# A change to a kernel

A Trainium2 kernel in raw Bass for eight cores. Each change is traced through the code before it is run; then its result is given, and at the end why.

## The inputs

From the reference program:

~~~python
D_MODEL = 1024
BATCH = 16
SEQ = 2048
DEPTH = 2
EPS = 1e-6
POOL_WINDOWS = (2, 4, 8, 16)
POOL_GROUPS = 4
POOL_DH = D_MODEL // 8
POOL_WIDTH = POOL_GROUPS * POOL_DH
CONV_WIDTH = D_MODEL // 2
CONV_K = 3
AB_IN = POOL_WIDTH + 3 * CONV_WIDTH
AB_OUT = POOL_WIDTH + CONV_WIDTH
SGU_CHUNK = 128
SGU_GROUPS = 4
SGU_DH = D_MODEL // 8
SGU_WIDTH = SGU_GROUPS * SGU_DH
SB_HEADS = 8
SB_DH = 64
SB_WIDTH = SB_HEADS * SB_DH
SB_BLOCK = 128
CD_IN = 2 * SGU_WIDTH + 3 * SB_WIDTH
CD_OUT = SGU_WIDTH + SB_WIDTH
D_FF = 4 * D_MODEL
N_AB = (DEPTH + 1) // 2
N_CD = DEPTH // 2
kernel_name = 'hybrid_pool_conv_sgu_stickbreak_trunk'
def setup_inputs(seed: int = 0) -> dict:
    key = jax.random.key(seed)
    ks = jax.random.split(key, 20)
    nrm = jax.random.normal
    f32 = jnp.float32
    res_scale = 1.0 / math.sqrt(2 * DEPTH)
    return {
        'x': nrm(ks[0], (BATCH, SEQ, D_MODEL), f32),
        'mix_norm_g': 1.0 + 0.01 * nrm(ks[1], (DEPTH, D_MODEL), f32),
        'mlp_norm_g': 1.0 + 0.01 * nrm(ks[2], (DEPTH, D_MODEL), f32),
        'ab_w_in': nrm(ks[3], (N_AB, D_MODEL, AB_IN), f32) * D_MODEL ** -0.5,
        'pool_w': nrm(ks[4], (N_AB, POOL_GROUPS, POOL_DH, POOL_DH), f32) * POOL_DH ** -0.5,
        'pool_scale': 1.0 + 0.02 * nrm(ks[5], (N_AB, POOL_GROUPS, POOL_DH), f32),
        'conv_w': nrm(ks[6], (N_AB, CONV_K, CONV_WIDTH), f32) * CONV_K ** -0.5,
        'conv_b': 0.01 * nrm(ks[7], (N_AB, CONV_WIDTH), f32),
        'ab_w_out': nrm(ks[8], (N_AB, AB_OUT, D_MODEL), f32) * AB_OUT ** -0.5 * res_scale,
        'cd_w_in': nrm(ks[9], (N_CD, D_MODEL, CD_IN), f32) * D_MODEL ** -0.5,
        'sgu_norm_g': 1.0 + 0.01 * nrm(ks[10], (N_CD, SGU_WIDTH), f32),
        'sgu_norm_b': 0.01 * nrm(ks[11], (N_CD, SGU_WIDTH), f32),
        'sgu_w': nrm(ks[12], (N_CD, SGU_GROUPS, SGU_CHUNK, SGU_CHUNK), f32) * SGU_CHUNK ** -0.5,
        'sgu_b': 1.0 + 0.01 * nrm(ks[13], (N_CD, SGU_GROUPS, SGU_CHUNK), f32),
        'cd_w_out': nrm(ks[14], (N_CD, CD_OUT, D_MODEL), f32) * CD_OUT ** -0.5 * res_scale,
        'mlp_w1': nrm(ks[15], (DEPTH, D_MODEL, D_FF), f32) * D_MODEL ** -0.5,
        'mlp_w2': nrm(ks[16], (DEPTH, D_FF, D_MODEL), f32) * D_FF ** -0.5 * res_scale,
        'final_norm_g': 1.0 + 0.01 * nrm(ks[17], (D_MODEL,), f32),
    }
~~~

## The kernel

This version passes the check below. Parts that the changes do not touch are left out, as marked.

~~~python
import contextlib
import numpy as np
import concourse.bass as bass
import concourse.mybir as mybir
from concourse.bass_utils import run_bass_kernel_spmd
F32 = mybir.dt.float32
BF16 = mybir.dt.bfloat16
AF = mybir.ActivationFunctionType
ALU = mybir.AluOpType
NCORES = 8
SEQ = 2048
D = 1024
NSEQ = 2
EPS = 1e-6
NEG = -30000.0
# ... lines 16 to 25 stand in the diff
    while i > 0:
        p = (i - 1) // 2
# ... lines 28 to 49 left out
class T:
    __slots__ = ("w", "rs")
    def __init__(self):
        self.w = None
# ... lines 54 to 60 stand in the diff
MARGIN = 0.6
LEAF = 8.0
DMARGIN = 5.0
AMARGIN = 1.5
DMA_FIX = 2.8
DMA_RATE = 0.23
class Sched:
    def __init__(self):
        self.ops = []
    def alias(self, new, old):
        pend = []
        for t in old:
            if t.w is not None:
                pend.append(t.w)
            pend.extend(t.rs)
        pend = list(dict.fromkeys(pend))
        for t in new:
            t.rs = t.rs + pend
# ... lines 79 to 84 stand in the diff
        o.dur = dur
        o.lat = lat
        o.nbytes = nbytes
        o.aset = aset
        o.idx = len(self.ops)
        o.sig = dma is not None
# ... lines 91 to 107 left out
    def order(self):
# ... lines 109 to 135 left out
        ready = {e: [] for e in ENGS}
# ... lines 137 to 141 left out
        aset = None
        out = []
        n = len(ops)
        while len(out) < n:
# ... lines 146 to 175 left out
            for x in o.succ:
                r = end + SEMLAT
# ... lines 178 to 184 stand in the diff
                if x.npend == 0:
                    heap_push(ready[x.eng], (x.ready, x.idx))
        self.seq = out
        return out
    def place_waits(self):
# ... lines 190 to 193 left out
        for o in self.seq:
# ... lines 195 to 217 left out
            o.waits = list(best.values())
# ... lines 219 to 229 left out
    def prepare(self, nc, st, finals):
        esem = {e: st.enter_context(nc.semaphore("s_" + e)) for e in ENGS}
        dsem = {k: st.enter_context(nc.semaphore("d_%d" % i)) for i, k in enumerate(self.dma_keys)}
        def semval(d):
            if d.dma is not None:
                return dsem[d.dma], 16 * d.val
            return esem[d.eng], d.val2
        def run(name, eng):
            for o in self.by[name]:
                for d in o.waits:
# ... lines 240 to 242 left out
                if o.dma is not None:
                    ins.then_inc(dsem[o.dma], 16)
                elif o.sig:
                    ins.then_inc(esem[name], 1)
# ... lines 247 to 255 left out
        self.rs = []
class GOp:
    __slots__ = ("eng", "fn", "waits", "dma", "chan", "val", "sig", "vc", "idx", "val2")
class GSched:
# ... lines 260 to 264 left out
    def alias(self, new_lts, old_lts):
        pend = []
        for t in old_lts:
            if t.w is not None:
                pend.append(t.w)
            pend.extend(t.rs)
        for t in new_lts:
            t.rs = list(t.rs) + pend
    def op(self, eng, fn, reads=(), writes=(), dma_key=None):
        o = GOp()
        o.eng = eng
        o.fn = fn
        o.dma = dma_key is not None
        o.sig = o.dma
# ... lines 279 to 288 left out
        waits = []
        for d in deps:
# ... lines 291 to 294 left out
            waits.append(d)
# ... lines 296 to 300 left out
        for d in waits:
            if d.chan not in best or best[d.chan].val < d.val:
                best[d.chan] = d
        o.waits = list(best.values())
# ... lines 305 to 312 left out
        vc = dict(cur)
        vc[o.chan] = o.val
        o.vc = vc
# ... lines 316 to 322 left out
    def prepare(self, st, final_waits=()):
# ... lines 324 to 333 left out
        esem = {e: st.enter_context(nc.semaphore("gs_" + e)) for e in ENGS}
        dsem = {k: st.enter_context(nc.semaphore("gd_%d" % i)) for i, k in enumerate(dma_keys)}
        def semval(d):
            if d.dma:
                return dsem[d.chan[1]], 16 * d.val
            return esem[d.eng], d.val2
        def run(engname, eng):
            for o in self.ops[engname]:
                for d in o.waits:
# ... lines 343 to 345 left out
                if o.sig:
                    if o.dma:
                        ins.then_inc(dsem[o.chan[1]], 16)
                    else:
                        ins.then_inc(esem[engname], 1)
# ... lines 351 to 389 left out
    wblk = np.ascontiguousarray(np.stack(blocks, 0)).astype(np.float32, copy=False)
    wmov = np.ascontiguousarray(np.stack([_mov(w, 512), _mov(w, 2048)], 0))
# ... lines 392 to 425 left out
    return dict(wblk=wblk, wmov=wmov, cf=cf, cb=cb, sg=sg)
# ... lines 427 to 450 left out
class GeneralBuilder:
# ... lines 452 to 454 left out
        self.S = GSched(nc)
        self.xT, self.wblk, self.wmov, self.cf_d, self.cb_d, self.sg_d, self.oT = dram
# ... lines 457 to 461 left out
        self.blk_next = 0
        self.blk_use = 0
        self.bank_rr = 0
    def sb(self, name, shape, dt, off=None):
# ... lines 466 to 468 left out
        nbytes = n * (4 if dt == F32 else 2)
        nbytes = (nbytes + 31) // 32 * 32
# ... lines 471 to 479 left out
        self.hT, _ = self.sb("hT", [128, 8, SEQ], F32)
        self.xn, _ = self.sb("xn", [128, 8, SEQ], BF16)
        self.mix, _ = self.sb("mix", [128, 8, SEQ], BF16)
        self.wring, _ = self.sb("wring", [128, GRING, 1024], BF16)
        self.cf, _ = self.sb("cfs", [128, 2176], F32)
        self.cb, _ = self.sb("cbs", [128, 1152], BF16)
        self.wmt, _ = self.sb("wmt", [128, 512], BF16)
        self.ms, _ = self.sb("ms", [128, 2, 512], F32)
# ... lines 488 to 506 left out
        self.rt = []
# ... lines 508 to 524 left out
        self.sgst, o = self.sb("sgst", [128, 1024], F32, off=o)
# ... lines 526 to 582 left out
        self.S.alias([t for t in cur if t not in keep], old)
        self.scr_cur = grp
    def bank(self):
        i = self.bank_rr
        self.bank_rr = (self.bank_rr + 1) % 8
        return i
    def bank_ap(self, i):
        return self.ps[i // 2][:, (i % 2) * 512:(i % 2) * 512 + 512]
    def prefetch(self):
        while self.blk_next < self.blk_use + GRING and self.blk_next < self.blk_total:
            gb = self.blk_next
            slot = gb % GRING
            b = gb % NBLK
            self.S.op("pool",
                      (lambda slot, b: (lambda e: e.dma_start(out=self.wring[:, slot, :], in_=self.wblk[b])))(slot, b),
                      writes=[self.L_ring[slot]], dma_key=("ring", slot))
            self.blk_next += 1
# ... lines 600 to 605 left out
    def mm(self, out_ap, pairs, reads, writes, skip=False, first=True, last=True):
# ... lines 607 to 618 left out
        slot, Lr = self.next_block()
# ... lines 620 to 628 left out
        S = self.S
# ... lines 630 to 644 left out
        S = self.S
# ... lines 646 to 692 left out
        S = self.S
        self.rmsnorm(8 + 16 * l)
        self.use_scratch("rt")
        rr = [0]
# ... lines 697 to 715 left out
        S = self.S
# ... lines 717 to 720 left out
        T = SEQ
# ... lines 722 to 803 left out
        S = self.S
# ... lines 805 to 852 left out
            def fn(pe):
                ins = None
                for g in range(4):
                    ins = pe.matmul(self.bank_ap(bj)[:, g * 128:(g + 1) * 128], lhsT=vnb[:, g * 128:(g + 1) * 128],
                                    rhs=self.wmt[:, g * 128:(g + 1) * 128], start=True, stop=True,
                                    skip_group_check=True)
                return ins
# ... lines 860 to 944 left out
        S = self.S
# ... lines 946 to 951 left out
        c0 = max(0, b - 4 * Tq) * 128
# ... lines 953 to 1009 left out
    def build(self, st):
# ... lines 1011 to 1018 left out
        return self.S.prepare(st, final_waits=self.out_ops)
class Builder:
    def __init__(self, wseq=None):
        nc = self.nc = bass.Bass("TRN2", target_bir_lowering=False)
        self.S = Sched()
        self.xT = nc.dram_tensor("xT", [NSEQ, D, SEQ], F32, kind="ExternalInput").ap()
        self.wblk = nc.dram_tensor("wblk", [NBLK, 128, 1024], F32, kind="ExternalInput").ap()
        self.wmov = nc.dram_tensor("wmov", [2, 128, 4096], F32, kind="ExternalInput").ap()
        self.cf_d = nc.dram_tensor("cf", [128, 2176], F32, kind="ExternalInput").ap()
        self.cb_d = nc.dram_tensor("cb", [128, 1152], F32, kind="ExternalInput").ap()
        self.sg_d = nc.dram_tensor("sg", [128, 1024], F32, kind="ExternalInput").ap()
        self.ncf_d = nc.dram_tensor("ncf", [128, 144], F32, kind="ExternalInput").ap()
# ... lines 1031 to 1046 stand in the diff
    def sb(self, name, shape, dt, at=None):
        n = 1
        for s in shape[1:]:
            n *= s
        nbytes = (n * (2 if dt == BF16 else 4) + 31) // 32 * 32
# ... lines 1052 to 1055 left out
        return self.nc.alloc_sbuf_tensor_at(name, list(shape), dt, offset=at), at, at + nbytes
    def alloc(self):
        nc = self.nc
        new = self.sb
        self.h = [new("h%d" % s, [128, 2, 8, 512], F32)[0] for s in range(2)]
        xn = [new("xn%d" % s, [128, 2, 8, 512], BF16) for s in range(2)]
        self.xn = [x[0] for x in xn]
        hid = [new("hid%d" % i, [128, 2, 8, 512], BF16) for i in range(2)]
# ... lines 1064 to 1072 stand in the diff
        self.wmt = new("wmt", [128, 512], BF16)[0]
        self.ones = new("ones", [128, 128], BF16)[0]
# ... lines 1075 to 1083 left out
        at = mx[1][1]
        self.K, _, at = new("K", [128, 4, 1024], BF16, at=at)
        self.V, _, at = new("V", [128, 8, 512], BF16, at=at)
        at = hid[0][1]
        self.XB, _, at = new("XB", [128, 1024], F32, at=at)
        self.PR, _, at = new("PR", [128, 1026], F32, at=at)
        self.Y, _, at = new("Y", [128, 1024], F32, at=at)
        self.PA, _, at = new("PA", [128, 1040], F32, at=at)
        self.X1, _, at = new("X1", [128, 1040], F32, at=at)
        self.X2, _, at = new("X2", [128, 1040], F32, at=at)
# ... lines 1094 to 1100 stand in the diff
        self.stg = [[], []]
        for s in range(2):
            at = xn[s][1]
# ... lines 1104 to 1110 left out
        self.t_h = [[[T() for c in range(8)] for t in range(2)] for s in range(2)]
        self.t_xn = [[[T() for c in range(8)] for t in range(2)] for s in range(2)]
# ... lines 1113 to 1120 stand in the diff
        self.t_pah = [[T() for c in range(4)] for s in range(2)]
        self.t_AT = [T() for i in range(NAT)]
        self.t_st6 = [T() for i in range(8)]
        self.t_K = [[T() for t in range(2)] for a in range(4)]
        self.t_V = [T() for n in range(8)]
# ... lines 1126 to 1131 left out
        self.t_bank = [T() for i in range(8)]
# ... lines 1133 to 1144 left out
    def bank(self, kind):
        l = BANKS[kind]
        i = self.rr.get(kind, 0)
        self.rr[kind] = i + 1
# ... lines 1149 to 1189 stand in the diff
            n = len(pairs)
            for i, (l, r) in enumerate(pairs):
                ins = pe.matmul(out, lhsT=l, rhs=r, start=(i == 0), stop=(i == n - 1),
                                **({"skip_group_check": True} if skip else {}))
            return ins
        return self.S.op("pe", fn, rd=rd, wr=wr, dur=dur)
    def acc(self, out, l, r, start, stop, rd, wr, dur=0.22):
        return self.S.op("pe", lambda e: e.matmul(out, lhsT=l, rhs=r, start=start, stop=stop), rd=rd, wr=wr, dur=dur)
    def act(self, out, in_, func, rd, wr, n, aset=None, **kw):
        return self.S.op("act", lambda e: e.activation(out=out, in_=in_, func=func, **kw), rd=rd, wr=wr,
                         dur=0.17 + n * 0.00083, aset=aset)
    def tt(self, eng, out, a, b, op, rd, wr, dur):
        return self.S.op(eng, lambda e: e.tensor_tensor(out=out, in0=a, in1=b, op=op), rd=rd, wr=wr, dur=dur)
    def stt(self, out, a, sc, b, op0, op1, rd, wr, dur=0.8, eng="dve"):
        return self.S.op(eng, lambda e: e.scalar_tensor_tensor(out=out, in0=a, scalar=sc, in1=b, op0=op0, op1=op1),
                         rd=rd, wr=wr, dur=dur)
    def ts(self, eng, out, a, s1, s2, op0, op1, rd, wr, dur):
        kw = {} if op1 is None else {"op1": op1}
        return self.S.op(eng, lambda e: e.tensor_scalar(out=out, in0=a, scalar1=s1, scalar2=s2, op0=op0, **kw),
# ... lines 1209 to 1229 stand in the diff
        S.op("sp", lambda e: e.dma_start(out=self.cf[:], in_=self.ncf_d), wr=[self.t_cf], dur=0.4, dma="cf", nbytes=73728,
             boost=1000.0)
# ... lines 1232 to 1238 left out
    def setup2(self):
        S = self.S
        S.op("pool", lambda e: e.dma_start(out=self.cb[:, 640:1408], in_=self.ncb_d[:, 640:1408]), rd=[self.t_mx[0][0][0]], wr=[self.t_fm], dur=0.55,
             dma="fm", nbytes=170000)
        S.op("sp", lambda e: e.dma_start(out=self.sgst[:], in_=self.sg_d), rd=[self.t_mx[0][0][0]], wr=[self.t_sg], dur=0.4, dma="sg", nbytes=524288)
# ... lines 1244 to 1249 stand in the diff
        for g in range(4):
            self.stt(self.R[:, g, :], ba[:, g * 128:(g + 1) * 128], self.cf[:, 65 + g:66 + g], self.R[:, g, :],
                     ALU.mult, ALU.add, [self.t_bank[bi], self.t_cf, self.t_R], [self.t_R], 0.35)
    def load_x(self, s, p, tiles=(0, 1), after=()):
# ... lines 1254 to 1259 left out
        S = self.S
        h, xn, th, tx = self.h[s], self.xn[s], self.t_h[s][t], self.t_xn[s][t]
        steps = []
        def squares(q):
            def f():
                r = range(q * 4, q * 4 + 4)
                self.act(xn[:, t, q * 4:q * 4 + 4, :], h[:, t, q * 4:q * 4 + 4, :], AF.Square,
                         [th[c] for c in r], [tx[c] for c in r], 2048)
            return f
        st = {}
# ... lines 1270 to 1311 left out
            def f():
                self.act(xn[:, t, c, :], h[:, t, c, :], AF.Square, [th[c]], [tx[c]], 512)
                if final is not None:
                    self.act(h[:, t, c, :], h[:, t, c, :], AF.Copy, [th[c], self.t_cf], [th[c]], 512,
                             scale=self.cf[:, gcol + c:gcol + c + 1])
# ... lines 1317 to 1320 left out
    def norm(self, s, gcol, final=None):
        return self.norm_tile(s, 0, gcol, final) + self.norm_tile(s, 1, gcol, final)
    def layer0_in(self, s, p, m, tiles=(0, 1), first=True, last=True):
        S = self.S
        mx, tm = self.mx[m], self.t_mx[m]
        xn, tx = self.xn[s], self.t_xn[s]
# ... lines 1327 to 1339 left out
            def f():
                for t in tiles:
                    bi = self.bank("pool")
                    c = (t - t0) * 512
                    self.mms(self.bap(bi), [(self.cb[:, 128 + g * 128:256 + g * 128], pb[:, c:c + 512])],
                             [self.t_cb, self.t_pb], [self.t_bank[bi]], 0.25)
                    self.act(mx[:, t, g, :], self.bap(bi), AF.Copy, [self.t_bank[bi], self.t_cf], [tm[t][g]], 512,
                             scale=cf[:, 40 + g:41 + g])
            return f
        def xb_step(i):
            def f():
                if i == 0:
                    begin()
                def ev(t, bi):
                    c = (t - t0) * 512
                    self.act(XB[:, c:c + 512], self.bap(bi), AF.Copy, [self.t_bank[bi]], [self.t_XB[t - t0]], 512)
                self.proj((0, 4 * i, 0), xn, tx, ev, tiles, fine=fresh and i == 0)
# ... lines 1357 to 1363 left out
                def ev(t, bi):
                    c = (t - t0) * 512
                    self.tt("dve", PR[:, 2 + c:514 + c], self.bap(bi), XB[:, c:c + 512], ALU.mult,
                            [self.t_bank[bi], self.t_XB[t - t0]], [self.t_PR], 0.69)
# ... lines 1368 to 1379 left out
            def f():
                def ev(t, bi):
                    c = (t - t0) * 512
                    self.tt("dve", mx[:, t, 4 + i, :], self.bap(bi), Y[:, c:c + 512], ALU.mult,
                            [self.t_bank[bi], self.t_Y], [tm[t][4 + i]], 0.69)
                self.proj((0, 4 * i + 2, 0), xn, tx, ev, tiles)
                if i > 0:
                    pool_mm(4 - i)()
# ... lines 1388 to 1396 left out
                def ev(t, bi):
                    c = (t - t0) * 512
                    self.act(PA[:, 16 + c:528 + c], self.bap(bi), AF.Copy, [self.t_bank[bi]], [self.t_PA[t - t0]], 512)
# ... lines 1400 to 1423 left out
        steps = []
# ... lines 1425 to 1431 left out
    def resid(self, s, c):
        def ev(t, bi):
            self.tt("dve", self.h[s][:, t, c, :], self.bap(bi), self.h[s][:, t, c, :], ALU.add,
# ... lines 1435 to 1481 stand in the diff
        xn, tx = self.xn[s], self.t_xn[s]
        cf = self.cf
        def mov(which, evac):
            slots = []
            def chunk(n):
# ... lines 1487 to 1502 stand in the diff
            self.cp("dve", self.V[:, n, :], self.bap(bi), [self.t_bank[bi]], [self.t_V[n]], 0.69)
# ... lines 1504 to 1520 left out
            def ev(t, bi):
                self.act(mx[:, t, g, :], self.bap(bi), AF.Gelu, [self.t_bank[bi]], [tm[t][g]], 512, aset="gelu")
# ... lines 1523 to 1528 left out
                def fn(pe):
                    ins = None
                    for n in range(4):
                        ins = pe.matmul(ba[:, n * 128:(n + 1) * 128], lhsT=self.vnb[:, t * 4 + n, g * 128:(g + 1) * 128],
                                        rhs=self.wmt[:, g * 128:(g + 1) * 128], start=True, stop=True, skip_group_check=True)
                    return ins
# ... lines 1535 to 1546 left out
        steps = [begin] + v
# ... lines 1548 to 1555 left out
    def attention(self, s, p):
        S = self.S
        mx, tm = self.mx[0], self.t_mx[0]
        floor = self.cb[:, 640:1408]
        steps = []
        cnt = [0]
# ... lines 1562 to 1567 stand in the diff
            def f():
# ... lines 1569 to 1577 left out
                segs = []
# ... lines 1579 to 1585 stand in the diff
                zb = BANKS["z"]
                zt = [self.t_bank[x] for x in zb]
                def fz(pe):
                    ins = None
                    for lo, hi, src in segs:
                        for hh in range(2):
                            hp = slice(hh * 64, hh * 64 + 64)
# ... lines 1593 to 1599 stand in the diff
                self.act(k2[:, :, c0:384], z2[:, :, c0:384], AF.Sigmoid, zt, [tk], 2 * (384 - c0), aset="sig", scale=-0.125)
# ... lines 1601 to 1627 left out
                vb = [(jj, b) for jj, b in enumerate(blocks) if b >= 0]
                def fv(pe):
                    ins = None
# ... lines 1631 to 1642 stand in the diff
            return f
        steps.append(begin)
        for a in range(4):
            for t in range(2):
                for qb in range(4):
# ... lines 1648 to 1665 stand in the diff
                done += 1
        for g in side[done:]:
            g()
    def program(self):
        self.setup()
        for p in range(2):
# ... lines 1672 to 1682 left out
            m1, l1 = self.layer0_in(1, p, 1)
            self.weave(m1[:8] + self.out_proj(0, 0, 0), [])
            self.weave(m1[8:], self.norm(0, 8))
# ... lines 1686 to 1710 stand in the diff
                self.weave(d1, self.norm_tile(1, 0, 32, final=0) + [lambda: self.load_x(1, 1, (0,))])
# ... lines 1712 to 1717 left out
        S = self.S
# ... lines 1719 to 1723 left out
        bi = self.bank("n")
        self.mms(self.bap(bi)[:, 0:1], [(self.ones[:], self.fl3[:, 0:1])], [t3, self.t_ones], [self.t_bank[bi]], 0.1)
        self.flag_op = self.cp("dve", self.fl4[:, 0:1], self.bap(bi)[:, 0:1], [self.t_bank[bi]], [t4], 0.1)
        self.flag_op.sig = True
    def build(self):
        nc = self.nc
        S = self.S
        S.order()
        S.place_waits()
        with contextlib.ExitStack() as st:
            run, wait_for = S.prepare(nc, st, self.finals)
            gbar = st.enter_context(nc.semaphore("gbar"))
# ... lines 1736 to 1784 left out
~~~

## The check

Each version is built for the chip and then run in the instruction-level simulator with its race detector on. The run must end, and the outputs must be finite and agree with the reference within bounds. A version can fail by a data race, a semaphore race, a deadlock, NaN or inf, wrong values, a read of memory that it has not written, or a refusal by the build. The simulator fills memory that was never written with NaN and refuses most reads of bytes that still belong to an earlier tile.

## Change 1, to the kernel above

~~~diff
--- before.py
+++ after.py
@@ -16,10 +16,11 @@
 ENGS = ("pe", "act", "dve", "pool", "sp")
 NBLK = 172
 GRING = 5
-RING = 8
+RING = 12
 NAT = 5
+OUTS = True
 MM8 = 1.735
-BANKS = {"g": (0, 1, 2, 3), "z": (4, 5), "pv": (6,), "n": (7,), "pool": (4, 5)}
+BANKS = {"g": (0, 1, 2, 3), "z": (4, 5), "pv": (6,), "n": (7,), "pool": (4, 5), "u": (0, 1, 2, 3), "d": (0, 1, 2, 3)}
 def heap_push(h, x):
     h.append(x)
     i = len(h) - 1
@@ -54,7 +55,7 @@
         self.rs = []
 class Op:
     __slots__ = ("eng", "fn", "deps", "dma", "dur", "lat", "nbytes", "idx", "late", "start", "end",
-                 "sig", "chan", "val", "val2", "vc", "waits", "succ", "npend", "ready", "aset", "boost")
+                 "sig", "chan", "val", "val2", "vc", "waits", "succ", "npend", "ready", "aset", "boost", "tight")
 SEMLAT = 0.12
 SLACK = 0.3
 STRETCH = 1.3
@@ -79,6 +80,7 @@
     def op(self, eng, fn, rd=(), wr=(), dur=0.1, dma=None, nbytes=0, lat=0.0, aset=None, boost=0.0):
         o = Op()
         o.boost = boost
+        o.tight = False
         o.eng = eng
         o.fn = fn
         o.dma = dma
@@ -178,7 +180,7 @@
                 if o.dma is not None and x.dma is None and o.eng == "sp":
                     r += DMARGIN if o.lat == 0.0 else AMARGIN
                 if x.eng == "pe":
-                    r = end if e == "pe" else r + MARGIN
+                    r = end if e == "pe" else (r if x.tight else r + MARGIN)
                 if r > x.ready:
                     x.ready = r
                 x.npend -= 1
@@ -1031,16 +1033,25 @@
         self.bsb_d = nc.dram_tensor("bsb", [128, 512], F32, kind="ExternalInput").ap()
         self.ncb_d = nc.dram_tensor("ncb", [128, 1408], F32, kind="ExternalInput").ap()
         self.wsc = nc.dram_tensor("wsc", [NBLK + 8, 128, 1024], BF16, kind="Internal").ap()
+        self.wcm = nc.dram_tensor("wcm", [NBLK // 2, 128, 3584], BF16, kind="Internal").ap()
+        self.kvd = nc.dram_tensor("kvd", [2, 128, 2048], BF16, kind="Internal").ap()
         self.t_wsc = {}
+        self.t_wcm = {}
+        self.t_kvd = [[T(), T()], [T(), T()]]
         self.oT = nc.dram_tensor("oT", [NSEQ, D, SEQ], F32, kind="ExternalOutput").ap()
         self.ps = [nc.alloc_psum_tensor("ps%d" % i, [128, 1024], F32) for i in range(4)]
         self.off = 16512
         self.lim = 229344
         self.recording = wseq is None
         self.wseq = [] if wseq is None else wseq
-        self.blk_next = 0
-        self.blk_use = 0
-        self.blk_free = 0
+        self.seq_next = 0
+        self.seq_use = 0
+        self.pos_next = 0
+        self.pos_use = 0
+        self.pos_free = 0
+        self.used = set()
+        self.ncmb = 0
+        self.wgt = {}
         self.rr = {}
         self.finals = []
         self.alloc()
@@ -1064,9 +1075,10 @@
         self.hid = [x[0] for x in hid]
         mx = [new("mix%d" % i, [128, 2, 8, 512], BF16) for i in range(2)]
         self.mx = [x[0] for x in mx]
-        self.ring = new("ring", [128, RING, 1024], BF16)[0]
-        self.Kh = [new("Kh%d" % s, [128, 4, 256], BF16)[0] for s in range(2)]
-        self.Vh = [new("Vh%d" % s, [128, 2, 512], BF16)[0] for s in range(2)]
+        self.ring = new("ring", [128, RING, 512], BF16)[0]
+        self.TT, tt_at, _ = new("TT", [128, 3, 4, 512], BF16)
+        self.Kh = new("Kh", [128, 4, 256], BF16)[0]
+        self.Vh = new("Vh", [128, 2, 512], BF16)[0]
         self.cf = new("cfs", [128, 144], F32)[0]
         self.R = new("R", [128, 4, 128], F32)[0]
         self.cb = new("cbs", [128, 1408], BF16)[0]
@@ -1094,7 +1106,7 @@
         self.pb, _, at = new("pb", [128, 1024], BF16, at=at)
         assert at <= hid[1][2]
         self.vnb = new("vnb", [128, 8, 512], BF16, at=hid[1][1])[0]
-        self.sgst = new("sgst", [128, 1024], F32)[0]
+        self.sgst = new("sgst", [128, 1024], F32, at=tt_at)[0]
         self.keep = [[None, None], [None, None]]
         self.C = [[None, None], [None, None]]
         self.A = [[None, None], [None, None]]
@@ -1113,8 +1125,9 @@
         self.t_hid = [[[T() for c in range(8)] for t in range(2)] for i in range(2)]
         self.t_mx = [[[T() for c in range(8)] for t in range(2)] for i in range(2)]
         self.t_ring = [T() for i in range(RING)]
-        self.t_Kh = [T(), T()]
-        self.t_Vh = [T(), T()]
+        self.t_TT = [[T(), T()] for i in range(3)]
+        self.t_Kh = T()
+        self.t_Vh = T()
         self.t_cf, self.t_R, self.t_cb, self.t_wmt, self.t_fl, self.t_sg, self.t_ones, self.t_fm = T(), T(), T(), T(), T(), T(), T(), T()
         self.t_ms = [T(), T()]
         self.t_prh = [[T() for c in range(4)] for s in range(2)]
@@ -1149,41 +1162,81 @@
         return l[i % len(l)]
     def bap(self, i):
         return self.ps[i // 2][:, (i % 2) * 512:(i % 2) * 512 + 512]
+    def size(self, key):
+        return 2 if key[0] < 2 else (4 if key[2] == 0 else 3)
+    def runs(self, pos, n):
+        i = pos % RING
+        if i + n <= RING:
+            return [(i, 0, n)]
+        return [(i, 0, RING - i), (0, RING - i, n)]
+    def load(self, key, pos, n):
+        kind, b, j = key
+        S = self.S
+        cast = False
+        rd = []
+        if kind == 2:
+            src = self.wcm[b // 2][:, j * 2048:j * 2048 + n * 512]
+            rd = self.t_wcm[b][j]
+        elif key in self.t_wsc:
+            src = self.wsc[b if kind == 0 else NBLK + 4 * b + j]
+            rd = [self.t_wsc[key]]
+        else:
+            cast = True
+            src = self.wblk[b] if kind == 0 else self.wmov[b][:, j * 1024:(j + 1) * 1024]
+            if self.seq_next < 4:
+                rd = [self.t_h[0][0][3]]
+            elif self.pos_next < RING:
+                rd = [self.t_h[0][1][3]]
+        for i, a, e in self.runs(pos, n):
+            w = e - a
+            out = self.ring[:, i:i + w, :].rearrange("p a b -> p (a b)")
+            S.op("pool", (lambda out, sr: (lambda eng: eng.dma_start(out=out, in_=sr)))(out, src[:, a * 512:e * 512]),
+                 rd=rd, wr=[self.t_ring[x] for x in range(i, i + w)], dur=0.55, dma=("ring", i),
+                 nbytes=w * (115000 if cast else 75000))
+        if cast and self.keep_std(key) and self.seq_next >= 16:
+            t = self.t_wsc[key] = T()
+            dst = self.wsc[b if kind == 0 else NBLK + 4 * b + j]
+            for i, a, e in self.runs(pos, n):
+                self.store_ring(dst[:, a * 512:e * 512], i, e - a, t)
+    def store_ring(self, dst, i, w, t):
+        src = self.ring[:, i:i + w, :].rearrange("p a b -> p (a b)")
+        self.S.op("sp", lambda eng: eng.dma_start(out=dst, in_=src), rd=[self.t_ring[x] for x in range(i, i + w)], wr=[t],
+                  dur=0.4, dma=("wst", i), nbytes=w * 75000)
+    def is_cmb(self, b):
+        return (OUTS and (16 <= b < 24 or 100 <= b < 108)) or (24 <= b < 88 and (b - 24) % 16 >= 8) or (b >= 108 and (b - 108) % 16 >= 8)
+    def keep_std(self, key):
+        return key[0] == 1 or not self.is_cmb(key[1]) or key[1] >= 108 + 56
     def prefetch(self):
-        while not self.recording and self.blk_next < len(self.wseq) and self.blk_next < self.blk_free + RING:
-            slot = self.blk_next % RING
-            key = self.wseq[self.blk_next]
-            kind, b, j = key
-            gate = []
-            if self.blk_next < RING:
-                gate = [self.t_h[0][0][3]] if self.blk_next < 4 else [self.t_h[0][1][3]]
-            row = b if kind == 0 else NBLK + 4 * b + j
-            if key in self.t_wsc:
-                self.S.op("pool", (lambda slot, src: (lambda e: e.dma_start(out=self.ring[:, slot, :], in_=src)))(
-                    slot, self.wsc[row]), rd=[self.t_wsc[key]], wr=[self.t_ring[slot]], dur=0.55, dma=("ring", slot),
-                    nbytes=150000)
-            else:
-                src = self.wblk[b] if kind == 0 else self.wmov[b][:, j * 1024:(j + 1) * 1024]
-                self.S.op("pool", (lambda slot, src: (lambda e: e.dma_start(out=self.ring[:, slot, :], in_=src)))(slot, src),
-                          rd=gate, wr=[self.t_ring[slot]], dur=0.55, dma=("ring", slot), nbytes=230000)
-                if self.blk_next < 16:
-                    self.blk_next += 1
-                    continue
-                t = self.t_wsc[key] = T()
-                self.S.op("sp", (lambda slot, dst: (lambda e: e.dma_start(out=dst, in_=self.ring[:, slot, :])))(
-                    slot, self.wsc[row]), rd=[self.t_ring[slot]], wr=[t], dur=0.4, dma=("wst", slot), nbytes=150000)
-            self.blk_next += 1
+        while not self.recording and self.seq_next < len(self.wseq):
+            key = self.wseq[self.seq_next]
+            n = self.size(key)
+            if self.pos_next + n > self.pos_free + RING:
+                break
+            self.load(key, self.pos_next, n)
+            self.seq_next += 1
+            self.pos_next += n
     def take(self, key):
         if self.recording:
             self.wseq.append(key)
         self.prefetch()
-        assert self.wseq[self.blk_use] == key
-        slot = self.blk_use % RING
-        self.blk_use += 1
-        return slot
-    def release(self):
-        self.blk_free = self.blk_use
+        assert self.wseq[self.seq_use] == key
+        self.seq_use += 1
+        n = self.size(key)
+        pos = list(range(self.pos_use, self.pos_use + n))
+        self.pos_use += n
+        return pos
+    def release(self, pos):
+        self.used.update(pos)
+        while self.pos_free in self.used:
+            self.used.discard(self.pos_free)
+            self.pos_free += 1
         self.prefetch()
+    def rs(self, p):
+        return self.ring[:, p % RING, :]
+    def rt(self, p):
+        return self.t_ring[p % RING]
+    def wk(self, pos, k):
+        return self.ring[:, pos[k // 4] % RING, (k % 4) * 128:(k % 4) * 128 + 128]
     def mms(self, out, pairs, rd, wr, dur, skip=False):
         def fn(pe):
             ins = None
@@ -1209,21 +1262,139 @@
                          rd=rd, wr=wr, dur=dur)
     def cp(self, eng, out, a, rd, wr, dur):
         return self.S.op(eng, lambda e: e.tensor_copy(out=out, in_=a), rd=rd, wr=wr, dur=dur)
-    def proj(self, key, src, t_src, evac, tiles=(0, 1), fine=False):
-        slot = self.take(key)
-        tr = self.t_ring[slot]
+    def proj(self, key, src, t_src, evac, tiles=(0, 1), fine=False, hold=False, kind="g"):
+        pos = self.take(key)
+        tr = [self.rt(x) for x in pos]
         for t in tiles:
-            bi = self.bank("g")
+            bi = self.bank(kind)
             if fine and t == 0:
                 for k in range(8):
-                    self.acc(self.bap(bi), self.ring[:, slot, k * 128:(k + 1) * 128], src[:, t, k, :], k == 0, k == 7,
-                             [tr, t_src[t][k]], [self.t_bank[bi]])
+                    self.acc(self.bap(bi), self.wk(pos, k), src[:, t, k, :], k == 0, k == 7,
+                             [tr[k // 4], t_src[t][k]], [self.t_bank[bi]])
                 evac(t, bi)
                 continue
-            pairs = [(self.ring[:, slot, k * 128:(k + 1) * 128], src[:, t, k, :]) for k in range(8)]
-            self.mms(self.bap(bi), pairs, [tr] + list(t_src[t]), [self.t_bank[bi]], MM8)
+            pairs = [(self.wk(pos, k), src[:, t, k, :]) for k in range(8)]
+            self.mms(self.bap(bi), pairs, tr + list(t_src[t]), [self.t_bank[bi]], MM8)
             evac(t, bi)
-        self.release()
+        if hold:
+            return pos
+        self.release(pos)
+    def combos(self, b, p1, p2, eng):
+        S = self.S
+        i = self.ncmb % 3
+        self.ncmb += 1
+        o = [self.TT[:, i, j, :] for j in range(4)]
+        tt_ = self.t_TT[i]
+        A11, A12, A21, A22 = self.rs(p1[0]), self.rs(p1[1]), self.rs(p2[0]), self.rs(p2[1])
+        r = [self.rt(x) for x in p1 + p2]
+        d = 0.43 if eng == "dve" else 1.1
+        self.tt(eng, o[0], A21, A22, ALU.add, [r[2], r[3]], [tt_[0]], d)
+        self.tt(eng, o[1], o[0], A11, ALU.subtract, [tt_[0], r[0]], [tt_[0]], d)
+        self.tt(eng, o[2], A12, o[1], ALU.subtract, [tt_[0], r[1]], [tt_[1]], d)
+        self.tt(eng, o[3], A11, A21, ALU.subtract, [r[0], r[2]], [tt_[1]], d)
+        dst = self.wcm[b // 2]
+        self.t_wcm[b] = [[], []]
+        for n, (part, c) in enumerate(((0, 1024), (1, 2048))):
+            t = T()
+            self.t_wcm[b][part].append(t)
+            S.op("sp", (lambda c, n: (lambda e: e.dma_start(out=dst[:, c:c + 1024], in_=self.TT[:, i, 2 * n:2 * n + 2, :]
+                                                            .rearrange("p a b -> p (a b)"))))(c, n),
+                 rd=[tt_[n]], wr=[t], dur=0.4, dma=("cst", i, n), nbytes=150000)
+        for k, a, e in self.runs(p1[0], 2):
+            t = T()
+            self.t_wcm[b][0].append(t)
+            self.store_ring(dst[:, a * 512:e * 512], k, e - a, t)
+        t = T()
+        self.t_wcm[b][1].append(t)
+        self.store_ring(dst[:, 3072:3584], p2[1] % RING, 1, t)
+    def pair_std(self, b, s, c, src, t_src, eng, kind):
+        st = {}
+        def one():
+            st["p"] = self.proj((0, b, 0), src, t_src, self.resid(s, c), hold=True, kind=kind)
+        def two():
+            p2 = self.proj((0, b + 1, 0), src, t_src, self.resid(s, c + 1), hold=True, kind=kind)
+            self.combos(b, st["p"], p2, eng)
+            self.release(st["p"] + p2)
+        return [one, two]
+    def tsum(self, X, tX):
+        TT, tT = self.TT, self.t_TT
+        self.tt("dve", TT[:, 0], X[:, 1, 0:4, :], X[:, 0, 0:4, :], ALU.subtract, tX[0][0:4] + tX[1][0:4], tT[0], 1.22)
+        for j in range(2):
+            r = slice(2 * j, 2 * j + 2)
+            k = slice(4 + 2 * j, 6 + 2 * j)
+            self.tt("dve", TT[:, 1, r, :], X[:, 1, k, :], TT[:, 0, r, :], ALU.subtract, tX[1][k] + tT[0], [tT[1][j]], 0.69)
+            self.tt("dve", X[:, 1, r, :], X[:, 1, k, :], X[:, 1, r, :], ALU.subtract, tX[1][k] + tX[1][r] + tT[0], tX[1][r], 0.69)
+            self.tt("dve", TT[:, 2, r, :], X[:, 0, k, :], TT[:, 1, r, :], ALU.subtract, tX[0][k] + [tT[1][j]], [tT[2][j]], 0.69)
+    def strassen(self, s, base, X, tX):
+        TT, tT = self.TT, self.t_TT
+        h, th = self.h[s], self.t_h[s]
+        def group(g):
+            b = base + 2 * g
+            c1, c2 = 2 * g, 2 * g + 1
+            st = {}
+            def prod(kind, hs, rhs, trhs, start):
+                bi = st[kind]
+                pos = st["pos"][hs]
+                pairs = [(self.ring[:, pos % RING, i * 128:i * 128 + 128], rhs(i)) for i in range(4)]
+                tb = self.t_bank[bi]
+                out = self.bap(bi)
+                def fn(pe):
+                    ins = None
+                    for i, (l, r) in enumerate(pairs):
+                        ins = pe.matmul(out, lhsT=l, rhs=r, start=start and i == 0, stop=(i == 3), skip_group_check=True)
+                    return ins
+                self.S.op("pe", fn, rd=[self.rt(pos)] + list(trhs), wr=[tb], dur=MM8 / 2).tight = True
+                self.release([pos])
+            def add(kind, t, c):
+                bi = st[kind]
+                self.tt("dve", h[:, t, c, :], self.bap(bi), h[:, t, c, :], ALU.add, [self.t_bank[bi], th[t][c]], [th[t][c]], 0.69)
+            def p1():
+                st["pos"] = self.take((2, b, 0))
+                i = self.rr.get("sb", 0) % 2
+                self.rr["sb"] = i + 1
+                st["a"], st["c"], st["b"] = 0, 1, 2 + i
+                prod("a", 0, lambda i: X[:, 0, i, :], tX[0][0:4], True)
+                self.act(self.bap(st["b"]), self.bap(st["a"]), AF.Copy, [self.t_bank[st["a"]]], [self.t_bank[st["b"]]], 470)
+            def p5():
+                prod("c", 2, lambda i: TT[:, 0, i, :], tT[0], True)
+                add("c", 1, c2)
+            def p6():
+                prod("b", 3, lambda i: TT[:, 1, i, :], tT[1], False)
+                add("b", 1, c1)
+            def p2():
+                prod("a", 1, lambda i: X[:, 0, 4 + i, :], tX[0][4:8], False)
+                add("a", 0, c1)
+            def p3():
+                st["pos"] = st["pos"] + self.take((2, b, 1))
+                prod("c", 4, lambda i: X[:, 1, 4 + i, :], tX[1][4:8], False)
+                add("c", 1, c1)
+            def p7():
+                prod("b", 5, lambda i: X[:, 1, i, :], tX[1][0:4], False)
+                add("b", 1, c2)
+            def p4():
+                prod("b", 6, lambda i: TT[:, 2, i, :], tT[2], False)
+                add("b", 0, c2)
+            return p1, p5, p6, p2, p3, p7, p4
+        steps = []
+        last = None
+        for g in range(4):
+            p1, p5, p6, p2, p3, p7, p4 = group(g)
+            steps += [p1, p5] + ([last] if last else []) + [p6, p2, p3, p7]
+            last = p4
+        steps.append(last)
+        pre = [lambda: self.tsum(X, tX)]
+        for f in steps:
+            self.wgt[f] = 0.25
+        self.wgt[pre[0]] = 0.0
+        return pre, steps
+    def pairs(self, s, base, X, tX, eng, kind):
+        if base in self.t_wcm:
+            pre, steps = self.strassen(s, base, X, tX)
+            return pre, steps
+        steps = []
+        for c in range(0, 8, 2):
+            steps += self.pair_std(base + c, s, c, X, tX, eng, kind)
+        return [], steps
     def setup(self):
         S = self.S
         S.op("dve", lambda e: e.memset(self.ones[:], 1.0), wr=[self.t_ones], dur=0.1)
@@ -1244,6 +1415,7 @@
         S.op("sp", lambda e: e.dma_start(out=self.R[:].rearrange("p g t -> p (g t)"), in_=self.bsb_d), rd=[self.t_mx[0][0][0]], wr=[self.t_R],
              dur=0.4, dma="bsb", nbytes=262144)
         self.tt("dve", self.wmt[:], self.sgst[:, 0:512], self.sgst[:, 512:1024], ALU.mult, [self.t_sg], [self.t_wmt], 0.7)
+        S.alias([x for y in self.t_TT for x in y], [self.t_sg])
         bi = self.bank("n")
         self.mms(self.bap(bi), [(self.ones[:], self.wmt[:])], [self.t_ones, self.t_wmt], [self.t_bank[bi]], 0.3)
         ba = self.bap(bi)
@@ -1435,47 +1607,64 @@
                     [self.t_bank[bi], self.t_h[s][t][c]], [self.t_h[s][t][c]], 0.69)
         return ev
     def out_proj(self, s, l, m):
-        base = 16 if l == 0 else 100
-        return [(lambda c: (lambda: self.proj((0, base + c, 0), self.mx[m], self.t_mx[m], self.resid(s, c))))(c)
-                for c in range(8)]
+        if not OUTS:
+            base = 16 if l == 0 else 100
+            return [(lambda c: (lambda: self.proj((0, base + c, 0), self.mx[m], self.t_mx[m], self.resid(s, c))))(c)
+                    for c in range(8)]
+        pre, steps = self.pairs(s, 16 if l == 0 else 100, self.mx[m], self.t_mx[m], "dve", "g")
+        return pre + steps
     def down_tiles(self, s, l, q):
         base = 24 if l == 0 else 108
         hd, td = self.hid[q % 2], self.t_hid[q % 2]
-        slots = []
         def step(t, c):
-            def f():
-                if t == 0:
-                    slots.append(self.take((0, base + q * 16 + 8 + c, 0)))
-                slot = slots[c]
-                bi = self.bank("g")
-                pairs = [(self.ring[:, slot, k * 128:(k + 1) * 128], hd[:, t, k, :]) for k in range(8)]
-                self.mms(self.bap(bi), pairs, [self.t_ring[slot]] + list(td[t]), [self.t_bank[bi]], MM8)
-                self.resid(s, c)(t, bi)
-                if t == 1:
-                    self.blk_free += 1
-                    self.prefetch()
-            return f
+            return lambda: self.proj((0, base + q * 16 + 8 + c, 0), hd, td, self.resid(s, c), (t,))
         return [step(0, c) for c in range(8)], [step(1, c) for c in range(8)]
-    def mlp(self, s, l):
+    def mlp(self, s, l, quarters=4):
         base = 24 if l == 0 else 108
         xn, tx = self.xn[s], self.t_xn[s]
         def up(q, j):
-            def f():
-                hd, td = self.hid[q % 2], self.t_hid[q % 2]
-                def ev(t, bi):
+            st = {}
+            def tile(t):
+                def f():
+                    hd, td = self.hid[q % 2], self.t_hid[q % 2]
+                    if t == 0:
+                        st["p"] = self.take((0, base + q * 16 + j, 0))
+                    pos = st["p"]
+                    bi = self.bank("u")
                     tb = self.t_bank[bi]
-                    self.act(self.bap(bi), self.bap(bi), AF.Relu, [tb], [tb], 450)
+                    self.mms(self.bap(bi), [(self.wk(pos, k), xn[:, t, k, :]) for k in range(8)],
+                             [self.rt(x) for x in pos] + tx[t], [tb], MM8)
+                    self.act(self.bap(bi), self.bap(bi), AF.Relu, [tb], [tb], 490)
                     self.act(hd[:, t, j, :], self.bap(bi), AF.Square, [tb], [td[t][j]], 512)
-                self.proj((0, base + q * 16 + j, 0), xn, tx, ev)
-            return f
-        def down(q, c):
-            def f():
-                self.proj((0, base + q * 16 + 8 + c, 0), self.hid[q % 2], self.t_hid[q % 2], self.resid(s, c))
-            return f
-        steps = []
-        for kind, q in ((up, 0), (up, 1), (down, 0), (up, 2), (down, 1), (up, 3), (down, 2), (down, 3)):
-            steps += [kind(q, j) for j in range(8)]
-        return steps
+                    if t == 1:
+                        self.release(pos)
+                self.wgt[f] = 0.5
+                return f
+            return [tile(0), tile(1)]
+        segs = [sum([up(q, j) for q in range(2) for j in range(8)], [])]
+        for q in range(quarters):
+            pre, d = self.pairs(s, base + q * 16 + 8, self.hid[q % 2], self.t_hid[q % 2], "dve" if l == 0 else "pool", "d")
+            d = pre + d
+            segs.append(d)
+            if q < 2:
+                segs.append(sum([up(q + 2, j) for j in range(8)], []))
+        return segs
+    def mix(self, a, b):
+        out = []
+        wa = sum(self.wgt.get(f, 1.0) for f in a)
+        wb = sum(self.wgt.get(f, 1.0) for f in b)
+        i = j = 0
+        xa = xb = 0.0
+        while i < len(a) or j < len(b):
+            if j >= len(b) or (i < len(a) and xa / wa <= xb / wb):
+                xa += self.wgt.get(a[i], 1.0)
+                out.append(a[i])
+                i += 1
+            else:
+                xb += self.wgt.get(b[j], 1.0)
+                out.append(b[j])
+                j += 1
+        return out
     def layer1_in(self, s, p):
         S = self.S
         mx, tm = self.mx[0], self.t_mx[0]
@@ -1487,16 +1676,15 @@
                 def f():
                     if n == 0:
                         for j in range(4):
-                            slots.append(self.take((1, which, j)))
+                            slots.extend(self.take((1, which, j)))
                     t = n // 4
                     c0 = (n % 4) * 128
                     bi = self.bank("g")
-                    pairs = [(xn[:, t, k, c0:c0 + 128], self.ring[:, slots[k // 2], (k % 2) * 512:(k % 2) * 512 + 512])
-                             for k in range(8)]
-                    self.mms(self.bap(bi), pairs, [self.t_ring[x] for x in slots] + tx[t], [self.t_bank[bi]], MM8)
+                    pairs = [(xn[:, t, k, c0:c0 + 128], self.rs(slots[k])) for k in range(8)]
+                    self.mms(self.bap(bi), pairs, [self.rt(x) for x in slots] + tx[t], [self.t_bank[bi]], MM8)
                     evac(n, bi)
                     if n == 7:
-                        self.release()
+                        self.release(slots)
                 return f
             return [chunk(n) for n in range(8)]
         def ev_v(n, bi):
@@ -1562,6 +1750,12 @@
         pv = {}
         def begin():
             S.alias(self.att_all(), self.xn_all(s))
+            if p == 1:
+                kd = self.kvd[s]
+                S.op("sp", lambda e: e.dma_start(out=self.Kh[:], in_=kd[:, 0:1024].rearrange("p (a n) -> p a n", a=4)),
+                     rd=[self.t_kvd[s][0]], wr=[self.t_Kh], dur=0.4, dma=("kvl", 0), nbytes=262144)
+                S.op("sp", lambda e: e.dma_start(out=self.Vh[:].rearrange("p a n -> p (a n)"), in_=kd[:, 1024:2048]),
+                     rd=[self.t_kvd[s][1]], wr=[self.t_Vh], dur=0.4, dma=("kvl", 1), nbytes=262144)
             for j in range(2):
                 S.op("pool", (lambda j: (lambda e: e.memset(self.A[s][j][:], 0.0)))(j), wr=[self.t_A[j]], dur=0.75)
         def unit(a, t, qb):
@@ -1579,7 +1773,7 @@
                 nh = sum(1 for b in blocks if 0 <= b < p * 8)
                 if nh:
                     b0 = max(0, gi - 2) - (p * 8 - 2)
-                    segs.append((c0, c0 + nh * 128, lambda hp: self.Kh[s][hp, a, b0 * 128:(b0 + nh) * 128]))
+                    segs.append((c0, c0 + nh * 128, lambda hp: self.Kh[hp, a, b0 * 128:(b0 + nh) * 128]))
                 m0 = max(p * 8, gi - 2) - p * 8
                 m1 = i + 1
                 segs.append((384 - (m1 - m0) * 128, 384, lambda hp: self.K[hp, a, m0 * 128:m1 * 128]))
@@ -1593,7 +1787,7 @@
                             ins = pe.matmul(self.bap(zb[hh])[:, lo:hi], lhsT=mx[hp, t, 4 + a, qb * 128:(qb + 1) * 128],
                                             rhs=src(hp), start=True, stop=True, skip_group_check=True)
                     return ins
-                rk = [self.t_K[a][x // 4] for x in range(m0, m1)] + ([self.t_Kh[s]] if nh else [])
+                rk = [self.t_K[a][x // 4] for x in range(m0, m1)] + ([self.t_Kh] if nh else [])
                 S.op("pe", fz, rd=rk + [tm[t][4 + a]], wr=zt, dur=0.35)
                 z2 = self.ps[zb[0] // 2][:].rearrange("p (b n) -> p b n", b=2)
                 k2 = keep[:].rearrange("p (b n) -> p b n", b=2)
@@ -1631,12 +1825,12 @@
                     for n, (jj, b) in enumerate(vb):
                         for hh in range(2):
                             vc = slice(a * 128 + hh * 64, a * 128 + hh * 64 + 64)
-                            lt = self.V[:, b - p * 8, vc] if b >= p * 8 else self.Vh[s][:, b - p * 8 + 2, vc]
+                            lt = self.V[:, b - p * 8, vc] if b >= p * 8 else self.Vh[:, b - p * 8 + 2, vc]
                             ins = pe.matmul(self.bap(pb)[hh * 64:hh * 64 + 64, qb * 128:(qb + 1) * 128], lhsT=lt,
                                             rhs=self.AT[ai][:, hh * 3 + jj, :], start=(n == 0), stop=(n == len(vb) - 1),
                                             skip_group_check=True)
                     return ins
-                rv = [self.t_V[b - p * 8] for jj, b in vb if b >= p * 8] + ([self.t_Vh[s]] if nh else [])
+                rv = [self.t_V[b - p * 8] for jj, b in vb if b >= p * 8] + ([self.t_Vh] if nh else [])
                 S.op("pe", fv, rd=rv + [self.t_AT[ai]], wr=[self.t_bank[pb]], dur=0.4)
                 if qb == 3:
                     self.cp("dve", mx[:, t, 4 + a, :], self.bap(pb), [self.t_bank[pb]], [tm[t][4 + a]], 0.69)
@@ -1648,18 +1842,23 @@
                     steps.append(unit(a, t, qb))
         def end():
             if p == 0:
-                self.cp("pool", self.Kh[s][:], self.K[:, :, 768:1024], [x[1] for x in self.t_K], [self.t_Kh[s]], 1.0)
-                self.cp("pool", self.Vh[s][:], self.V[:, 6:8, :], self.t_V[6:8], [self.t_Vh[s]], 1.0)
+                kd = self.kvd[s]
+                S.op("sp", lambda e: e.dma_start(out=kd[:, 0:1024].rearrange("p (a n) -> p a n", a=4), in_=self.K[:, :, 768:1024]),
+                     rd=[x[1] for x in self.t_K], wr=[self.t_kvd[s][0]], dur=0.4, dma=("kvs", 0), nbytes=262144)
+                S.op("sp", lambda e: e.dma_start(out=kd[:, 1024:2048], in_=self.V[:, 6:8, :].rearrange("p a n -> p (a n)")),
+                     rd=self.t_V[6:8], wr=[self.t_kvd[s][1]], dur=0.4, dma=("kvs", 1), nbytes=262144)
             S.alias(self.xn_all(s), self.att_all())
         steps.append(end)
         return steps
     def weave(self, main, side, upto=1.0, after=0.0):
-        n = len(main)
+        total = sum(self.wgt.get(f, 1.0) for f in main)
         m = len(side)
         done = 0
-        for i, f in enumerate(main):
+        acc = 0.0
+        for f in main:
             f()
-            x = ((i + 1) / n - after) / (upto - after)
+            acc += self.wgt.get(f, 1.0)
+            x = (acc / total - after) / (upto - after)
             want = min(m, max(0, int(m * x + 1e-9)))
             while done < want:
                 side[done]()
@@ -1686,25 +1885,25 @@
             l1()
             if p == 0:
                 self.setup2()
-            self.weave(self.mlp(0, 0), [])
+            self.weave(sum(self.mlp(0, 0), []), [])
             self.weave(self.out_proj(1, 0, 1), self.norm(0, 16))
             i0, e0 = self.layer1_in(0, p)
             self.weave(i0, self.norm(1, 8), upto=0.7)
             e0()
-            self.weave(self.mlp(1, 0), self.attention(0, p), upto=0.75)
+            self.weave(sum(self.mlp(1, 0), []), self.attention(0, p), upto=0.75)
             self.weave(self.out_proj(0, 1, 0), self.norm(1, 16))
             i1, e1 = self.layer1_in(1, p)
             self.weave(i1, self.norm(0, 24), upto=0.7)
             e1()
             m = self.mlp(0, 1)
-            self.weave(m[:40], self.attention(1, p), upto=0.75)
+            self.weave(sum(m[:4], []), self.attention(1, p), upto=0.75)
             self.weave(self.out_proj(1, 1, 0), [])
-            self.weave(m[40:], self.norm(1, 24), upto=0.5)
+            self.weave(sum(m[4:], []), self.norm(1, 24), upto=0.5)
             if p == 0:
                 side = self.norm(0, 32, final=0) + [lambda: self.load_x(0, 1)] + self.norm(0, 0)
             else:
                 side = self.norm(0, 32, final=1)
-            self.weave(self.mlp(1, 1)[:56], side)
+            self.weave(sum(self.mlp(1, 1, 3), []), side)
             d0, d1 = self.down_tiles(1, 1, 3)
             self.weave(d0, [])
             if p == 0:
~~~

### Trace

1. Hunks, in order.
- `RING` 8→12, `OUTS`, bank kinds "u", "d" = banks 0–3.
- `Op.tight` (three hunks): ordering heuristic.
- DRAM `wcm`, `kvd`; position counters.
- `ring` [128,12,512], new `TT` [128,3,4,512], single `Kh`/`Vh`.
- `sgst` placed at `tt_at`; trackers `t_TT`, `t_Kh`, `t_Vh`.
- `load`, `store_ring`, `prefetch`, `take`, `release` on half-block slots; semaphores ("ring",i), ("wst",i).
- `proj` hold/kind; `combos`, `pair_std`, `tsum`, `strassen`, `pairs`; semaphores ("cst",i,n); banks 0–3 fixed.
- `setup2` alias; `out_proj`, `down_tiles`, `mlp`, `mix`; `layer1_in` slots.
- `attention`: K/V halo through `kvd`; weighted `weave`; `program` slices.

2. Space, bytes per partition. Old: ring 16384, Kh 2×2048, Vh 2×2048, sgst 4096 = 28672. New: ring 12288, TT 12288, Kh 2048, Vh 2048, sgst inside TT = 28672. No growth against `self.lim`.

3. Semaphores added: ring and wst at most 4 more each, cst 6, kvs and kvl 4. Could one key have two DMAs in flight? ("ring",i) always writes slot i, so `t_ring[i]` orders them. A second ("wst",i) store follows a reload of slot i, which waits on the first store as a reader. ("cst",i,n) is tied to `tt_[n]` the same way. ("kvs",0) for s=1 follows the rewrite of K, which waits on the s=0 store. Each key carries one transfer at a time.

4. Ring. Pass 0 uses n=2 only, so positions stay even. `mov` holds 8 slots and `pair_std` 4, both within 12. In `strassen` each `prod` releases its slot; at p3 of group g all older positions are free (the previous p4 ran before p6), so 3 more fit. A wrapped load, pos 10 with n=4, gives runs (10,0,2),(0,2,4): two DMAs on separate keys. The new `down_tiles` takes each block per tile, one at a time. In pass 0, `keep_std` is true for b≥164; the t=0 load creates `t_wsc`, and the t=1 load reads `wsc` with `rd=[self.t_wsc[key]]`. A wrapped store writes `t` twice; the second write follows the first by `wr=[t]`. The dependency lines of `Sched.op` are left out.

5. Which path runs? Pass 0, s=0: `out_proj(0,0,0)` finds 16 absent from `t_wcm`, runs `pair_std` and `combos`. `out_proj(1,0,1)` is evaluated later, finds 16, and runs `strassen`, whose first step takes key (2,16,0). Prefetch of that key looks at most 12 positions ahead and `t_wcm[16]` was filled long before. For layer 1, `m = self.mlp(0, 1)` is std for four quarters; `mlp(1,1,3)` is built after `m[4:]` has run, so bases 116, 132, 148 exist. Slices: `m[:4]` = up0, up1, down0, up2, down1 = 40 blocks, matching the old `m[:40]`; `mlp(1,1,3)` gives 16+8+8+8+8+8 = 56 blocks, matching `[:56]`.

6. `wcm` layout. Columns 0:1024 = A11, A12; 1024:2048 = S1=A21+A22, S2=S1−A11; 2048:3072 = S3=A12−S2, S4=A11−A21; 3072:3584 = A22. Load j=0 reads 0:2048, j=1 reads 2048:3584, each with all writers of its part in `rd`. So hs 0..6 = A11, A12, S1, S2, S3, S4, A22. Row b//2 is at most 85 < 86. Every column has a writer before its read.

7. `tsum`. With B11=X[0,0:4], B21=X[0,4:8], B12=X[1,0:4], B22=X[1,4:8]: T1=B12−B11, T2=B22−T1, X[1,0:4] becomes T3=B22−B12, T4'=B21−T2. Is B12 overwritten before T1 reads it? The in-place op writes `tX[1][r]` and also reads `tT[0]`, which puts it after T1. X is not used again as B12: `mx[0]`, `mx[1]` and `hid` are rewritten before their next use. `combos` and `tsum` share TT through `t_TT`; `sgst` is handed over by the alias after the `wmt` product. Was TT used before `setup2`? Yes: `out_proj(0,0,0)` runs `combos` before `self.setup2()`. The sg DMA writes `self.sgst`, bytes 0:4096 of TT, which is all of `TT[:,0]`, with `wr=[self.t_sg]` and `rd=[self.t_mx[0][0][0]]` only.

8. Follow that. `combos` runs for b=16,18,20,22 with i=0,1,2,0. The last one writes `TT[:,0]` on DVE and two SP DMAs ("cst",0,0), ("cst",0,1) read it. The sg DMA then overwrites those bytes. The alias in `setup2` goes from `t_sg` to `t_TT`, not the other way, so `t_sg.rs` holds none of the TT accesses. The read of `t_mx[0][0][0]` waits only on the writer of mx[0], which precedes `out_proj`. The sg DMA is therefore ready right after `layer0_in(0,p,0)`, and the list scheduler may place it before the first `combos`, or among them. A DMA on the SP queue that reads what an earlier one writes is not ordered after it by issue; the Trainium skill, "DMA: Bandwidth & Descriptors", states that only the completion semaphore orders them. No printed line waits on ("cst",0,n) or on the DVE writes before the sg DMA, nor makes `combos` of b=16 wait on sg. The old `sgst` had its own bytes, so this edge was never needed. Lines 1232–1238 are left out.

9. Can an indirect chain order them? If sg is placed early, its reader, the `wmt` product on DVE, waits on "sg". The alias adds sg and that product to `t_TT.rs` only at trace time, after the four `combos` were recorded, so they carry no dependency. If DVE happens to run the `wmt` product before the first `combos` op, the wait on "sg" precedes the TT writes in DVE order, though no semaphore separates the product's read from the later write. mx[0] tile 0 group 0 is written during layer 0 input, and `m1[:8]` runs before `out_proj`, so early placement is plausible. On any other placement the DMA write overlaps TT[:,0] unordered, and `wmt` or `wcm` gets wrong data. The order is an accident of scheduling, not a printed dependency.

10. PSUM in `strassen`. Bank a: P1, then +P2 = C11. Bank c: P5 added to (1,c2), +P3 added to (1,c1). Bank b: ACT copies P1, then +P6 → (1,c1), +P7 → (1,c2), +P4' → (0,c2). C12=P1+P6+P5+P3, C22=P5+P1+P6+P7, C21=P1+P6+P7+A22(B21−T2). The algebra matches Winograd's form. The seed in b is written by ScalarE and p6 uses `start` false. The Trainium skill, "PSUM — Partial Sum Buffer", states that such a matmul accumulates where the bit is set. Banks 2 and 3 were last written by full 128×512 matmuls, so all bits are set and the seed is kept. Banks b alternate 2,3, and p4 of g runs before bank reuse at g+2. Woven norm and attention steps use banks 4–7. The fp32 PSUM→PSUM copy is legal on ScalarE.

11. Precision: the sums are rounded to bf16, which raises error somewhat; the bound is not printed.

12. `kvd`: stores at p=0 write both halves; loads at p=1 wait on `t_kvd`, and the s=1 load waits on the s=0 readers of `t_Kh`, `t_Vh`. At p=0, `nh` is 0, so the unwritten `Kh` is not read. Pool `tt` in `combos` touches SBUF only.

13. Weighing. The missing edge between the sg DMA and the two early `combos` on `TT[:,0]` is the first fault met, in pass 0 layer 0; it escapes only if the schedule happens to chain the accesses. Strassen rounding ranks below it. The forecast is a data race.

Verdict before the run: it fails with a data race (chance of passing: 35 in 100).

### Result

The version read memory that it had not written, or went out of bounds.

~~~text
RuntimeError: Attempt to read data for sbuf tensor sgst_86 (id: 49) accessed memory that's potentially conflicting with
  - TT_52 (line 1067, 
~~~

## Trying a fix

Step 8 found it: `sgst_86` is the shared slice read, `TT_52` from line 1067 the conflicting owner; the message is cut after that. The sg DMA must wait for earlier TT users. Similarly, `combos` reuses key ("wst", i) while a kept block's store may be in flight; it gets its own.

~~~diff
--- before.py
+++ after.py
@@ -1199,8 +1199,8 @@
             for i, a, e in self.runs(pos, n):
                 self.store_ring(dst[:, a * 512:e * 512], i, e - a, t)
-    def store_ring(self, dst, i, w, t):
+    def store_ring(self, dst, i, w, t, key="wst"):
         src = self.ring[:, i:i + w, :].rearrange("p a b -> p (a b)")
         self.S.op("sp", lambda eng: eng.dma_start(out=dst, in_=src), rd=[self.t_ring[x] for x in range(i, i + w)], wr=[t],
-                  dur=0.4, dma=("wst", i), nbytes=w * 75000)
+                  dur=0.4, dma=(key, i), nbytes=w * 75000)
     def is_cmb(self, b):
         return (OUTS and (16 <= b < 24 or 100 <= b < 108)) or (24 <= b < 88 and (b - 24) % 16 >= 8) or (b >= 108 and (b - 108) % 16 >= 8)
@@ -1304,5 +1304,5 @@
             t = T()
             self.t_wcm[b][0].append(t)
-            self.store_ring(dst[:, a * 512:e * 512], k, e - a, t)
+            self.store_ring(dst[:, a * 512:e * 512], k, e - a, t, "cmb")
         t = T()
         self.t_wcm[b][1].append(t)
@@ -1412,4 +1412,5 @@
         S.op("pool", lambda e: e.dma_start(out=self.cb[:, 640:1408], in_=self.ncb_d[:, 640:1408]), rd=[self.t_mx[0][0][0]], wr=[self.t_fm], dur=0.55,
              dma="fm", nbytes=170000)
+        S.alias([self.t_sg], [x for y in self.t_TT for x in y])
         S.op("sp", lambda e: e.dma_start(out=self.sgst[:], in_=self.sg_d), rd=[self.t_mx[0][0][0]], wr=[self.t_sg], dur=0.4, dma="sg", nbytes=524288)
         S.op("sp", lambda e: e.dma_start(out=self.R[:].rearrange("p g t -> p (g t)"), in_=self.bsb_d), rd=[self.t_mx[0][0][0]], wr=[self.t_R],
~~~

The new alias makes the sg DMA wait for every earlier writer and store of TT, and the alias already present makes later TT writers wait for the product. No space is added. The separate key adds at most 12 semaphores and keeps one transfer per key. The edges follow trace order, so no cycle should arise. The remaining risk is a hidden fault in the Strassen path or its bf16 rounding against a bound that is not printed. Chance of passing: 77 in 100.

The patched version passed the check.

The pass confirms that the alias before the sg DMA removes the refused read; the patched version was not run on a chip. It cures the fault and keeps the whole change. The DMA gives up its overlap with the early `combos`, including those on `TT[:,1]` and `TT[:,2]`, whose bytes `sgst` does not share; `self.t_TT[0]` would do. The `"cmb"` hunk rests on left-out lines 91 to 107, and no run tested it alone.

## Why change 1 failed

The deciding rule is in the code: `alias` appends pending ops to `t.rs`, so it binds only ops traced afterwards. The likely order is the sg DMA, a `combos` write to `TT[:,0]`, then the `wmt` product reading `sgst`. Before the change, separate bytes protected that read. In that order a chip would compute `wmt` from bf16 sums read as fp32, so the code implies real harm (not run).

The trace in hindsight. Steps 7 and 8 found the overlap and the one-way alias. Step 13 went wrong with "The forecast is a data race." It assumed, without checking, that the race detector would report the unordered writes first.

Step 9 traced only the order with the product "before the first `combos` op", and lumped the rest together as "any other placement", where it had the DMA write landing on `TT[:,0]`. That sentence is also too wide where it says that "`wmt` or `wcm` gets wrong data": a DMA that lands after the last early store of `TT[:,0]` has ended harms neither. It never set down the order DMA, TT write, `sgst` read. With two named tensors over the same bytes, that order pointed to a refused read. The message does not say why no race was reported first.

Step 4's "Pass 0 uses n=2 only, so positions stay even" is false. `strassen` runs in pass 0 for s=1 with n=4 and n=3, as step 5 itself shows. Step 4's "the t=0 load creates `t_wsc`" is false too: `mlp(0, 1)` loads b=164 to 171 earlier in pass 0, and that load creates the entries.

Step 3's "A second ("wst",i) store follows a reload of slot i" fails for b=164, 166, 168 and 170: `keep_std` is true there, so `load` stores the slot, and `combos` stores the same slot again under the same key with no reload between. No printed line orders those two stores, and lines 91 to 107 are left out. The patched version separates the keys.

The rounding concern of step 11 remains in the patched version, in `out_proj` and in the MLP down projections, and that version met the bounds.

To carry over. When a change places one named SBUF tensor over another and hands the bytes over with a one-way `alias`, list every use of the other tensor traced before that alias. Test whether one of its writes can fall between the load and the read, because the simulator can report that as a read of another tensor's bytes. Test also whether the load can land before an earlier read or store of the other tensor has ended.
